# A change to a kernel

A Trainium2 kernel in Tile for eight cores. Each change is traced through the code before it is run; then its result is given, and at the end why.

## The inputs

From the reference program:

~~~python
D_MODEL = 1024
BATCH = 1
SEQ = 512
DEPTH = 2
GRID_W = 64
CTX_LEN = 256
N_MIXERS = 2
RET_HEADS = 4
RET_QK_DIM = D_MODEL // RET_HEADS
RET_V_DIM = 2 * D_MODEL // RET_HEADS
RET_CHUNK = 128
ROPE_BASE = 10000.0
NA_HEADS = 16
NA_HEAD_DIM = D_MODEL // NA_HEADS
NA_MAX_KH = 8
NA_KW = 16
FFN_DIM = 2816
CONV_W = 3
NORM_EPS = 1e-6
kernel_name = "hybrid_retention_natten_convffn_dit"
_drawn_inputs = setup_float32
def setup_float32(seed: int = 0) -> dict:
    key = jax.random.key(0)
    ks = jax.random.split(key, 24)
    f32 = jnp.float32
    n_ret = (DEPTH + 1) // 2
    n_na = DEPTH // 2
    kh = min(NA_MAX_KH, SEQ // GRID_W)
    nrm = lambda k, shape, fan_in: jax.random.normal(k, shape, f32) * fan_in ** -0.5
    hk = RET_HEADS * RET_QK_DIM
    hv = RET_HEADS * RET_V_DIM
    dlog0 = jnp.asarray(np.log(-np.log(1.0 - 2.0 ** (-5.0 - np.arange(RET_HEADS)))).astype(np.float32))
    return {
        "x": jax.random.normal(ks[0], (BATCH, SEQ, D_MODEL), f32),
        "c": jax.random.normal(ks[1], (BATCH, D_MODEL), f32),
        "ctx": jax.random.normal(ks[2], (BATCH, CTX_LEN, D_MODEL), f32),
        "c_ctx": jax.random.normal(ks[3], (D_MODEL,), f32),
        "ada_w": nrm(ks[4], (DEPTH, D_MODEL, 6 * D_MODEL), D_MODEL),
        "ada_b": 0.02 * jax.random.normal(ks[5], (DEPTH, 6 * D_MODEL), f32),
        "norm1_w": 1.0 + 0.02 * jax.random.normal(ks[6], (DEPTH, D_MODEL), f32),
        "norm2_w": 1.0 + 0.02 * jax.random.normal(ks[7], (DEPTH, D_MODEL), f32),
        "ret_w_in": nrm(ks[8], (n_ret, D_MODEL, 2 * hk + 2 * hv), D_MODEL),
        "ret_decay_fwd": dlog0[None] + 0.01 * jax.random.normal(ks[9], (n_ret, RET_HEADS), f32),
        "ret_decay_bwd": dlog0[None] + 0.01 * jax.random.normal(ks[10], (n_ret, RET_HEADS), f32),
        "ret_w_out": nrm(ks[11], (n_ret, hv, D_MODEL), hv),
        "na_w_qkv": nrm(ks[12], (n_na, D_MODEL, 3 * D_MODEL), D_MODEL),
        "na_rpb": 0.02 * jax.random.normal(ks[13], (n_na, NA_HEADS, 2 * kh - 1, 2 * NA_KW - 1), f32),
        "na_w_out": nrm(ks[14], (n_na, D_MODEL, D_MODEL), D_MODEL),
        "ffn_w_up": nrm(ks[15], (DEPTH, D_MODEL, 2 * FFN_DIM), D_MODEL),
        "ffn_conv_w": nrm(ks[16], (DEPTH, CONV_W, 2 * FFN_DIM), CONV_W),
        "ffn_conv_b": 0.02 * jax.random.normal(ks[17], (DEPTH, 2 * FFN_DIM), f32),
        "ffn_w_down": nrm(ks[18], (DEPTH, FFN_DIM, D_MODEL), FFN_DIM),
        "final_norm_w": 1.0 + 0.02 * jax.random.normal(ks[19], (D_MODEL,), f32),
    }
def setup_float32(seed=0):
    import zlib
    import numpy as np
    out = dict(_drawn_inputs(seed))
    spreads = {}
    factors = {'norm1_w': 2.852,
     'norm2_w': 3.109,
     'na_rpb': 49.229,
     'ffn_conv_b': 3.662,
     'final_norm_w': 7.915}
    for name, (base, spread) in spreads.items():
        noise = np.random.default_rng([zlib.crc32(name.encode()), seed]).standard_normal(out[name].shape)
        drawn = base * np.exp(spread * noise) if base else spread * noise
        out[name] = __import__('jax').numpy.asarray(drawn.astype(out[name].dtype))
    for name, factor in factors.items():
        out[name] = (out[name] * factor).astype(out[name].dtype)
    return out
def setup_inputs():
    return {k: jnp.asarray(v).astype(jnp.bfloat16) for k, v in setup_float32(0).items()}
~~~

## The kernel

This version passes the check below. Parts that the changes do not touch are left out, as marked.

~~~python
from collections import deque
from contextlib import ExitStack
import ml_dtypes
import numpy as np
import concourse.bass as bass
from concourse import mybir
from concourse.libnrt import PhysicalAddress, get_dma_mask_from_physical, logical_to_physical_core_id
BF = mybir.dt.bfloat16
F32 = mybir.dt.float32
ALU = mybir.AluOpType
ACT = mybir.ActivationFunctionType
AX = mybir.AxisListType
EPS = 1e-6
ALL = [list(range(8))]
WM = [128, 128, 96]
NWROW = [0, 2, 1, 3]
KOFF = [0, 64, 192, 256]
NVAR = [0, 1, 1, 2]
def input_shard_spec():
    return {
        "ret_decay_fwd": (None, ("core_a", "core_b")),
        "ret_decay_bwd": (None, ("core_a", "core_b")),
    }
def _consts():
# ... lines 25 to 39 left out
    pair64 = (p[:, None] % 64 == p[None, :] % 64).astype(np.float32)
    pair32 = (p[:, None] % 32 == p[None, :] % 32).astype(np.float32)
# ... lines 42 to 63 left out
    return cb, mk, cf32, np.tile(rope, (4, 1))
def kernel(tc, ins, outs):
    nc = tc.nc
    V, S, G, PE = nc.vector, nc.scalar, nc.gpsimd, nc.tensor
# ... lines 68 to 73 left out
    scr = nc.dram_tensor("rpb_scr", [2, 8, 64, 8], BF)
    gscr = nc.dram_tensor("gate_scr", [6, 1024], F32)
    def ld(o, i):
        return nc.sync.dma_start(out=o, in_=i)
    def after(d, i):
        tc.add_manual_dep(d.ins, i.ins.name, mybir.DependencyInfo(
            mybir.DependencyClass.Sync, mybir.DependencyReason.DATA), reason="pace loads")
        return d
    pend = deque()
    bulk = []
    def pace(i, n=1):
        for _ in range(n):
            if pend:
                d = after(pend.popleft()(), i)
                if len(bulk) > 1:
                    after(d, bulk[-2])
                bulk.append(d)
    es = ExitStack()
    with es:
        K = es.enter_context(tc.sbuf_pool(name="keep", bufs=1))
        W = es.enter_context(tc.sbuf_pool(name="wts", bufs=1))
        PS = es.enter_context(tc.psum_pool(name="ps", bufs=1))
        def mmp(nm="mm"):
            return PS.tile([128, 512], F32, name=nm, tag="mm", bufs=5)
        def tpp(shape, dt=BF, nm="tp"):
            return PS.tile(shape, dt, name=nm, tag="tp", bufs=2)
        def warm(p, n):
            for _ in range(n):
                PE.matmul(p[:, 0:512], ident, masks[:, 0:512], start=True, stop=True)
        def smp(shape, nm="sm"):
            return PS.tile(shape, F32, name=nm, tag="sm", bufs=1)
        cb = K.tile([128, 416], BF, name="cb")
        pairb = K.tile([128, 256], BF, name="pairb")
        ident, ropep, bperm, bsel = cb[:, 0:128], cb[:, 128:256], cb[:, 256:384], cb[:, 384:416]
        cf = K.tile([128, 6], F32, name="cf")
        sq32 = K.tile([128, 384], F32, name="sq32")
        off, cfw, cbw, mhalf = cf[:, 0:1], cf[:, 1:3], cf[:, 3:5], cf[:, 5:6]
        id32, pair64, pair32 = sq32[:, 0:128], sq32[:, 128:256], sq32[:, 256:384]
        nwT = K.tile([128, 32], F32, name="nwT")
        cwT = K.tile([128, 6, 8], F32, name="cwT")
        gs1 = K.tile([128, 8, 4], F32, name="gs1")
        gs2 = K.tile([128, 8, 20], F32, name="gs2")
        Am = [K.tile([128, 8, 2], F32, name=f"Am{i}") for i in range(4)]
        Bm = [K.tile([128, 8, 2], F32, name=f"Bm{i}") for i in range(4)]
        GL = K.tile([128, 4, 512], F32, name="GL")
        GC = K.tile([128, 2, 256], F32, name="GC")
        wf = K.tile([128, 512], BF, name="wf")
        bias = K.tile([128, 2, 3, 256], BF, name="bias")
        xl = K.tile([128, 512], BF, name="xl")
        xc = K.tile([128, 256], BF, name="xc")
        onesb = K.tile([128, 1], BF, name="onesb")
        ssl_g = K.tile([64, 8], F32, name="ssl_g")
        ssc_g = K.tile([32, 8], F32, name="ssc_g")
        gol_g = [K.tile([128, 8, 64], BF, name=f"gol_g{f}") for f in range(2)]
        goc_g = K.tile([128, 8, 2, 32], BF, name="goc_g")
        hgl = K.tile([128, 4, 8, 128], BF, name="hgl")
        hgc = K.tile([128, 8, 256], BF, name="hgc")
        act_l = [K.tile([128, 8, 64], BF, name=f"act_l{m}") for m in range(3)]
        act_c = [K.tile([128, 8, 32], BF, name=f"act_c{m}") for m in range(3)]
        ol_g = K.tile([128, 8, 64], BF, name="ol_g")
        hgc4 = hgc[:].rearrange("p R (k t) -> p R k t", k=8)
        def hl(k):
            return hgl[:, k // 2, :, (k % 2) * 64:(k % 2) * 64 + 64]
        ada = W.tile([128, 2, 8, 768], BF, name="ada", tag="slotB")
        w_in = W.tile([128, 8, 3, 256], BF, name="w_in", tag="slotD")
        wout0 = W.tile([128, 16, 1024], BF, name="wout0", tag="slotA1")
        up0 = W.tile([128, 8, 2, 352], BF, name="up0", tag="up")
        qkv = W.tile([128, 8, 3, 128], BF, name="qkv")
        shared = [t[:] for t in (gs1, gs2, ssl_g, ssc_g, *gol_g, goc_g, hgl, hgc, *act_l, *act_c, ol_g)]
        cc = es.enter_context(tc.collective(replica_groups=ALL, shared_outs=shared, sems=38))
        nsem = [0]
        def bcast(o, i, repeat=None, rearrange=None):
            s = cc.sems[nsem[0]]
            nsem[0] += 1
            inc = cc.remote_dma_broadcast_einops(o, i, remote_sem=s, repeat=repeat, rearrange=rearrange)
            cc.wait_inc(s, inc, acquire=[o])
        P1 = ExitStack()
        E = P1.enter_context(tc.sbuf_pool(name="early", bufs=1))
        hT = [E.tile([128, 768], BF, name=f"hT{k}") for k in range(8)]
        adA = E.tile([4, 128], BF, name="adA")
        adB = E.tile([8, 128], BF, name="adB")
        cw = E.tile([8, 704], BF, name="cw")
        masks = K.tile([128, 768], BF, name="masks")
        rp = E.tile([30, 31], BF, name="rp")
        nw = E.tile([32, 128], BF, name="nw")
        dlog = E.tile([128, 2], BF, name="dlog")
        gr = E.tile([128, 6, 8], F32, name="gr")
        grT = E.tile([48, 128], F32, name="grT")
        m1 = E.tile([128, 4], F32, name="m1")
        m2 = E.tile([128, 20], F32, name="m2")
        wsb = E.tile([31, 2, 8, 8], BF, name="wsb")
        zt = E.tile([17, 128], BF, name="zt")
        V.memset(onesb[:], 1.0)
        V.memset(zt[:], 0.0)
        scv = E.tile([128, 8, 4], BF, name="scv")
        Dl = E.tile([128, 896], BF, name="Dl")
        Dc = E.tile([128, 384], BF, name="Dc")
        Cl = E.tile([128, 2, 512], BF, name="Cl")
        rr = K.tile([128, 8], F32, name="rr")
        cvec = E.tile([128, 2, 8], BF, name="cvec")
# ... lines 174 to 179 left out
        for t in range(6):
            xx = W.tile([128, 1024], BF, name=f"x{t}", tag=f"slotC{t}")
# ... lines 182 to 195 left out
        rof = E.tile([128, 144], F32, name="rof")
# ... lines 197 to 199 left out
        MS = ExitStack()
        MS.enter_context(tc.manual_schedule(engines={mybir.EngineType.DVE, mybir.EngineType.PE, mybir.EngineType.Activation, mybir.EngineType.Pool}))
        dummy = K.tile([128, 1], F32, name="dummy")
        S.activation(dummy[:], onesb[:], ACT.Exp)
        th = E.tile([128, 2, 8], F32, name="th")
# ... lines 205 to 207 left out
        slo = scv[:, :, 2:4].rearrange("p k v -> p v k")
        V.tensor_scalar(shi, th[:], 0.5, None, ALU.mult)
        V.scalar_tensor_tensor(slo, th[:], 0.5, shi, ALU.mult, ALU.subtract)
        def mk_ab(i, sh, sc):
            r = NWROW[i] * 8
            V.scalar_tensor_tensor(Am[i][:], sc, 1.0, nwT[:, r:r + 8].unsqueeze(2).broadcast_to([128, 8, 2]), ALU.add, ALU.mult)
            V.tensor_copy(Bm[i][:], sh)
        last_ev = [None, None]
        ss0 = E.tile([128, 6], F32, name="ss0")
        ms0 = E.tile([128, 6], F32, name="ms0")
        rs0 = E.tile([128, 6], F32, name="rs0")
        junk = E.tile([128, 1024], BF, name="junk", tag="pt4")
        junk2 = E.tile([128, 1024], BF, name="junk2", tag="sgl")
        dgs = {}
        def stats(pr):
            t = 2 * pr
            S.activation(junk[:], xt[t][:], ACT.Square, accum_out=ss0[:, t:t + 1])
            t += 1
            if pr == 2:
                S.activation(junk[:], xt[t][:], ACT.Square, accum_out=ss0[:, t:t + 1])
            else:
                V.tensor_tensor_reduce(junk2[:], xt[t][:], xt[t][:], 1.0, 0.0, ALU.mult, ALU.add, ss0[:, t:t + 1])
            a = slice(2 * pr, 2 * pr + 2)
            V.tensor_scalar(ms0[:, a], ss0[:, a], 1.0 / 1024, EPS, ALU.mult, ALU.add)
            G.tensor_tensor(rs0[:, a], ms0[:, a], mhalf.broadcast_to([128, 2]), ALU.pow)
        def diags(pr):
            for t in (2 * pr, 2 * pr + 1):
                d = E.tile([128, 128], BF, name="dg", bufs=4)
                V.tensor_scalar(d[:], ident, rs0[:, t:t + 1], None, ALU.mult)
                dgs[t] = d
        def evac(pr):
            v = 0 if pr < 2 else 1
            for k2 in range(4):
                ps = mmp()
                for kk in range(2):
                    k = 2 * k2 + kk
                    for u in range(2):
                        t = 2 * pr + u
                        PE.matmul(ps[:, kk * 256 + u * 128:kk * 256 + u * 128 + 128], xt[t][:, k * 128:(k + 1) * 128], dgs[t][:],
                                  start=True, stop=True)
                for kk in range(2):
                    k = 2 * k2 + kk
                    o, i = hT[k][:, pr * 256:(pr + 1) * 256], ps[:, kk * 256:(kk + 1) * 256]
                    if k2 % 2 == 0:
                        last_ev[0] = V.tensor_scalar(o, i, Am[0][:, k, v:v + 1], Bm[0][:, k, v:v + 1], ALU.mult, ALU.add)
                    else:
                        last_ev[1] = S.activation(o, i, ACT.Identity, scale=Am[0][:, k, v:v + 1], bias=Bm[0][:, k, v:v + 1])
        def ada_tile(ps, l, j):
            for k in range(8):
                PE.matmul(ps, ada[:, l, k, j * 128:(j + 1) * 128], scv[:, k, :], start=(k == 0), stop=False)
            if j < 2:
                b, n, i = adA, 4, l * 2 + j
            else:
                b, n, i = adB, 8, (l * 2 + j - 2 if j < 4 else 4 + 2 * l + j - 4)
            return PE.matmul(ps, b[:], bsel[0:n, 4 * i:4 * i + 4], start=False, stop=True)
        def fold(o, ps, n):
            return V.tensor_reduce(o.rearrange("p (j v) -> p j v", v=2), ps.rearrange("p (j s v) -> p j v s", s=2, v=2), AX.X, ALU.add)
        stats(0)
        pa = smp([128, 8])
        for j in range(2):
            ada_tile(pa[:, 4 * j:4 * j + 4], 0, j)
# ... lines 269 to 271 left out
        TI = []
        for i in range(2):
            T1 = E.tile([128, 448], F32, name="T1", bufs=2)
            G.iota(T1[:].rearrange("p (a b) -> p a b", b=8), [[1, 56], [64, 8]], base=-48 + 56 * i, channel_multiplier=0,
                   allow_small_or_imprecise_dtypes=True)
            TI.append(T1)
        Tc = E.tile([128, 384], F32, name="Tc", tag="o2")
        G.iota(Tc[:], [[1, 384]], base=-128, channel_multiplier=-1, allow_small_or_imprecise_dtypes=True)
        pn = tpp([128, 32])
        PE.transpose(pn[:], nw[:], ident[0:32, 0:32])
# ... lines 282 to 299 left out
        for k in range(0, 16, 2):
            pend.append(lambda k=k: ld(wout0[:, k:k + 2], wo[:, k:k + 2]))
        def q_up(t, l):
            u = ins["ffn_w_up"][l].rearrange("(k p) n -> p k n", p=128)
            for h in range(2):
                pend.append(lambda h=h: ld(t[:, :, h], u[:, :, bass.ds(pid * 352 + h * 2816, 352)]))
        def q_down(tl, l, lo, hi, step=2):
            d = ins["ffn_w_down"][l].rearrange("(R f) n -> R f n", f=352)
            for i in range(lo, hi, step):
                m, R = i // 8, i % 8
                pend.append(lambda i=i, m=m, R=R: ld(tl(i, step)[0:WM[m]], d[R:R + step, m * 128:m * 128 + WM[m], :].rearrange("R p n -> p R n")))
        q_up(up0, 0)
        qv = ins["na_w_qkv"][0].rearrange("(k p) n -> p k n", p=128)
        wd0a = W.tile([128, 8, 1024], BF, name="wd0a", tag="slotA2")
# ... lines 314 to 322 left out
        for t, o in ((rco, 0), (rsi, 1)):
            G.tensor_tensor(t.rearrange("p (c r) -> p c r", r=8), rof[:, 8 * o:8 * o + 8].unsqueeze(1).broadcast_to([128, 64, 8]),
                            rof[:, 16 + 64 * o:80 + 64 * o].unsqueeze(2).broadcast_to([128, 64, 8]), ALU.mult)
        def decay_scalars():
            nl = E.tile([128, 2], F32, name="nl")
            S.activation(nl[:], dlog[:], ACT.Exp)
            lfb = E.tile([128, 2], F32, name="lfb")
            V.tensor_scalar(lfb[:], nl[:], -1.0, None, ALU.mult)
            bfw = E.tile([128, 2], F32, name="bfw")
            bbw = E.tile([128, 2], F32, name="bbw")
            bo = E.tile([128, 2], F32, name="bo")
            V.tensor_scalar(bfw[:], cfw, lfb[:, 0:1], None, ALU.mult)
            V.tensor_scalar(bbw[:], cbw, lfb[:, 1:2], None, ALU.mult)
            V.tensor_scalar(bo[:, 0:1], off, lfb[:, 0:1], None, ALU.mult)
            V.tensor_scalar(bo[:, 1:2], off, nl[:, 1:2], None, ALU.mult)
            return nl, lfb, bfw, bbw, bo
        def two_sided(dst, t, n, o):
            a = E.tile([128, 512], F32, name="da", tag="ga")
            b = E.tile([128, 512], F32, name="db", tag="gb")
            if o:
                V.tensor_scalar(a[:, 0:n], t[:, 0:n], lfb[:, 0:1], bo[:, 0:1], ALU.mult, ALU.add)
                V.tensor_scalar(b[:, 0:n], t[:, 0:n], nl[:, 1:2], bo[:, 1:2], ALU.mult, ALU.add)
            else:
                V.tensor_scalar(a[:, 0:n], t[:, 0:n], lfb[:, 0:1], None, ALU.mult)
                V.tensor_scalar(b[:, 0:n], t[:, 0:n], nl[:, 1:2], None, ALU.mult)
            V.tensor_tensor(a[:, 0:n], a[:, 0:n], b[:, 0:n], ALU.min)
            S.activation(dst, a[:, 0:n], ACT.Exp)
        def cross(jb):
            a = E.tile([128, 512], F32, name="da", tag="ga")
            b = E.tile([128, 512], F32, name="db", tag="gb")
            S.activation(a[:], Ti[:], ACT.Exp, scale=lfb[:, 0:1], bias=bfw[:, jb:jb + 1])
            S.activation(b[:], Ti[:], ACT.Exp, scale=nl[:, 1:2], bias=bbw[:, jb:jb + 1])
            V.tensor_tensor(Cl[:, jb], a[:], b[:], ALU.add)
        qk = [W.tile([128, 768], BF, name=f"qk{m}", tag=f"slotC{m}") for m in range(2)]
        qkt = hgl[:].rearrange("p a R t -> p (a R t)")
        def qk_part(m, p, c, h):
            for k in range(8):
                i = PE.matmul(p, w_in[:, k, 0, m * 128:(m + 1) * 128], hT[k][:, c:h], start=(k == 0), stop=(k == 7))
            return i
        def qk_mm(m, n):
# ... lines 363 to 375 left out
            pc = mmp()
            pace(i, n)
            raw = E.tile([128, 512], BF, name="raw", bufs=2)
            S.activation(raw[:], pl[:], ACT.Identity)
            qk_part(m, pc[:, 0:256], 512, 768)
            S.activation(qk[m][:, 512:768], pc[:, 0:256], ACT.Identity)
            return pl, raw
        def rope_of(m, pl, raw):
            pr = mmp()
            PE.matmul(pr[:], ropep, raw[:], start=True, stop=True)
            t1 = E.tile([128, 512], F32, name="t1", tag="ga")
            t2 = E.tile([128, 512], F32, name="t2", tag="gb")
            V.tensor_tensor(t1[:], pl[:], rco, ALU.mult)
            V.tensor_tensor(t2[:], pr[:], rsi, ALU.mult)
            V.tensor_tensor(qk[m][:, 0:512], t1[:], t2[:], ALU.add)
        vt = E.tile([128, 6, 256], BF, name="vt")
        def v_mm(t):
            pv = mmp()
            for k in range(8):
                i = PE.matmul(pv[:, 0:256], hT[k][:, t * 128:(t + 1) * 128], w_in[:, k, 1], start=(k == 0), stop=(k == 7))
            S.activation(vt[:, t], pv[:, 0:256], ACT.Identity)
            if t < 4:
                pace(i, 1 + t // 3)
        def small_loads():
            def gl(o, i):
                return after(gld(out=o, in_=i), gs1_sent)
# ... lines 402 to 412 left out
            for h in range(2):
                gl(wf[h * 64:(h + 1) * 64], ins["final_norm_w"][h * 512:(h + 1) * 512].unsqueeze(0).broadcast_to([64, 512]))
        Ti = E.tile([128, 512], F32, name="Ti", tag="pt4")
        G.iota(Ti[:].rearrange("p (a b) -> p a b", b=8), [[1, 64], [64, 8]], base=0, channel_multiplier=0,
               allow_small_or_imprecise_dtypes=True)
        scal = []
        prev = qk_mm(0, 2)
        nl, lfb, bfw, bbw, bo = scal
        two_sided(Dl[:, 0:448], TI[0], 448, True)
        two_sided(Dl[:, 448:896], TI[1], 448, True)
        cur = qk_mm(1, 2)
        rope_of(0, *prev)
# ... lines 425 to 433 left out
        cc.wait_inc(qs, 32, acquire=[qkt[:, 0:1536]])
        pa2 = smp([128, 40])
        mods = [(0, 2), (0, 3), (1, 0), (1, 1), (1, 2), (1, 3), (0, 4), (0, 5), (1, 4), (1, 5)]
        todo = [lambda: cross(0), lambda: cross(1), lambda: two_sided(Dc[:], Tc, 384, False), lambda: None, lambda: None]
        for t in range(1, 6):
            v_mm(t)
# ... lines 440 to 451 left out
        wd0b = W.tile([128, 12, 1024], BF, name="wd0b", tag="slotB")
        q_down(lambda i, n: wd0b[:, i - 8:i - 8 + n], 0, 8, 20)
        PT2 = [W.tile([128, 2, 512], BF, name=f"PT{i}", tag=f"slotC{4 + i}") for i in range(2)]
        PT2.append(E.tile([128, 2, 512], BF, name="PT4", tag="pt4"))
        PT = [PT2[i // 2][:, i % 2] for i in range(6)]
        PTc = E.tile([128, 2, 256], BF, name="PTc")
        sgl = E.tile([128, 2, 512], BF, name="sgl", tag="sgl")
        sgc = E.tile([128, 2, 256], BF, name="sgc")
        QD, KD = (qk[0][:], qkt[:, 0:768]), (qk[1][:], qkt[:, 768:1536])
        def scores(jb):
            ps = mmp()
            for d in range(2):
                i = PE.matmul(ps[:], KD[d][:, jb * 128:(jb + 1) * 128], QD[d][:, 0:512], start=(d == 0), stop=(d == 1))
            D = Dl[:, 384 - 128 * jb:896 - 128 * jb] if jb < 4 else Cl[:, jb - 4]
            V.scalar_tensor_tensor(PT[jb], ps[:], 0.0625, D, ALU.mult, ALU.mult)
            return i
        def gate(m, o, c0, c1):
            pl = mmp()
            for k in range(8):
                i = PE.matmul(pl[:, 0:c1 - c0], w_in[:, k, 2, m * 128:(m + 1) * 128], hT[k][:, c0:c1], start=(k == 0), stop=(k == 7))
            S.activation(o[:, m], pl[:, 0:c1 - c0], ACT.Silu)
            return i
# ... lines 474 to 480 left out
        for i, o in ((1, 0), (2, 4), (3, 8)):
            t = K.tile([128, 16, 2], F32, name=f"adt{i}")
            V.tensor_copy(t[:].rearrange("p (R j) v -> p R j v", j=2), gs2[:, :, o:o + 4].rearrange("p R (j v) -> p R j v", v=2))
            mk_ab(i, t[:, 0:8], t[:, 8:16])
        for i, o, v in ((0, 12, 0), (1, 12, 0), (2, 16, 0), (3, 16, 0), (4, 12, 1), (5, 12, 1)):
            V.tensor_copy(gr[:, i].rearrange("p (R j) -> p R j", j=2),
                          gs2[:, 4 * (i % 2):4 * (i % 2) + 4, o:o + 4].rearrange("p R (j v) -> p R j v", v=2)[:, :, :, v])
        def gate_loads(gates, i=None):
            for t, row, g in gates:
                n = 512 if row < 4 else 256
                q = 1024 // n
                p = 128 // q
                for a in range(q):
                    d = nc.sync.dma_start(out=t[a * p:(a + 1) * p, g], in_=gscr[row, a * n:(a + 1) * n].unsqueeze(0).broadcast_to([p, n]))
                    if i is not None:
                        after(d, i)
        go = [E.tile([128, 512], BF, name=f"go{f}", tag="ga" if f == 0 else "gb") for f in range(2)]
        o2 = E.tile([128, 2, 768], BF, name="o2", tag="o2")
        pss = smp([64, 16])
        sss = E.tile([64, 16], F32, name="sss")
        for ft in range(2):
            pl = mmp()
            for jb in range(6):
                i = PE.matmul(pl[:], vt[:, jb, ft * 128:(ft + 1) * 128], PT[jb], start=(jb == 0), stop=(jb == 5))
            V.tensor_tensor(go[ft][:], pl[:], sgl[:, ft], ALU.mult)
            S.activation(o2[:, ft, 0:512], pl[:], ACT.Square)
            bcast(gol_g[ft][:], go[ft][:], rearrange="R p (S t) -> S p R t")
            if ft == 0:
                pg = tpp([48, 128], F32)
                PE.transpose(pg[:], gr[:].rearrange("p a b -> p (a b)"), id32)
# ... lines 511 to 517 left out
        def ctx_scores(jb):
            ps = mmp()
            for d in range(2):
                PE.matmul(ps[:, 0:256], KD[d][:, 512 + jb * 128:512 + (jb + 1) * 128], QD[d][:, 512:768], start=(d == 0), stop=(d == 1))
            V.scalar_tensor_tensor(PTc[:, jb], ps[:, 0:256], 0.0625, Dc[:, 128 - 128 * jb:384 - 128 * jb], ALU.mult, ALU.mult)
        ctx_scores(0)
        ctx_scores(1)
        wp = mmp()
        warm(wp, 2)
        for r in range(8):
            for ft in range(2):
                PE.matmul(pss[:, r:r + 1], o2[:, ft, r * 64:(r + 1) * 64], onesb[:], start=(ft == 0), stop=(ft == 1))
        V.tensor_copy(sss[:, 0:8], pss[:, 0:8])
        bcast(ssl_g[:], sss[:, 0:8], rearrange="R p S -> S p R")
        pace(cc.last_trigger, 2)
        for m in range(2):
            gate(m, sgc, 512, 768)
        goc = E.tile([128, 2, 256], BF, name="goc")
        for ft in range(2):
            pc = mmp()
            for jb in range(2):
                PE.matmul(pc[:, 0:256], vt[:, 4 + jb, ft * 128:(ft + 1) * 128], PTc[:, jb], start=(jb == 0), stop=(jb == 1))
            V.tensor_tensor(goc[:, ft], pc[:, 0:256], sgc[:, ft], ALU.mult)
            S.activation(o2[:, ft, 512:768], pc[:, 0:256], ACT.Square)
        bcast(goc_g[:], goc[:], rearrange="R p f (S t) -> S p R f t")
        for h in range(2):
            V.tensor_copy(cwT[:, 3 * h:3 * h + 2], pcw[:, 3 * h:3 * h + 2])
            V.tensor_copy(cwT[0:96, 3 * h + 2], pcw[0:96, 3 * h + 2])
        def send_ssc():
            for r in range(8):
                for ft in range(2):
                    PE.matmul(pss[0:32, 8 + r:9 + r], o2[:, ft, 512 + r * 32:512 + (r + 1) * 32], onesb[:], start=(ft == 0), stop=(ft == 1))
            V.tensor_copy(sss[0:32, 8:16], pss[0:32, 8:16])
            bcast(ssc_g[:], sss[0:32, 8:16], rearrange="R p S -> S p R")
        send_ssc()
        P1.close()
        X = es.enter_context(tc.sbuf_pool(name="xst", bufs=1, reuse_waits="tile"))
        yl = X.tile([128, 512], F32, name="yl")
        yc = X.tile([128, 256], F32, name="yc")
        x1l = X.tile([128, 512], F32, name="x1l", tag="xl", bufs=2)
        x1c = X.tile([128, 256], F32, name="x1c", tag="xc", bufs=2)
        sqs = [K.tile([128, 2], F32, name=f"sq{i}") for i in range(8)]
        jkl = K.tile([128, 512], BF, name="jkl")
        LAT = (0, 512, 64, 2, pair64, "l")
        CTX = (1, 256, 32, 4, pair32, "c")
        wd0c = [W.tile([128, 1024], BF, name=f"wd0c{i}", tag=f"slotC{i}") for i in range(4)]
        q_down(lambda i, n: wd0c[i - 20][:].unsqueeze(1), 0, 20, 24, 1)
        def wd0(i):
            return wd0a[:, i] if i < 8 else wd0b[:, i - 8] if i < 20 else wd0c[i - 20][:]
        for j in range(3):
            pend.append(lambda j=j: ld(qkv[:, :, j], qv[:, :, bass.ds(pid * 128 + j * 1024, 128)]))
        naout = W.tile([128, 8, 1024], BF, name="naout", tag="slotD")
        nov = ins["na_w_out"][0].rearrange("(k p) n -> p k n", p=128)
        for k in range(0, 8, 2):
            pend.append(lambda k=k: ld(naout[:, k:k + 2], nov[:, k:k + 2]))
        def parts(st):
            return [slice(0, 320), slice(320, 512)] if st[0] == 0 else [slice(0, 256)]
        def add_sq(st, o, y, x, sq):
            for c in parts(st):
                V.tensor_tensor(o[:, c], y[:, c], x[:, c], ALU.add)
            for s, c in enumerate(parts(st)):
                if s == 0:
                    S.activation(jkl[:, c], o[:, c], ACT.Square, accum_out=sq[:, 0:1])
                else:
                    V.tensor_tensor_reduce(jkl[:, c], o[:, c], o[:, c], 1.0, 0.0, ALU.mult, ALU.add, sq[:, 1:2])
        def op_rstd(st, g):
            i = st[0]
            pd = smp([128, 8])
            PE.matmul(pd[:], (pair64[0:64], pair32[0:32])[i], g[:], start=True, stop=True)
            ts = X.tile([128, 4], F32, name=f"ts{i}")
            V.tensor_reduce(ts[:], pd[:].rearrange("p (h v) -> p h v", v=2), AX.X, ALU.add)
            V.tensor_scalar(ts[:], ts[:], 1.0 / 512, EPS, ALU.mult, ALU.add)
            G.tensor_tensor(rr[:, 4 * i:4 * i + 4], ts[:], mhalf.broadcast_to([128, 4]), ALU.pow)
        def op_mm(st, h, p, npace):
            i, w, nt, q, _, _ = st
            for kk in range(4):
                R, ft = 2 * h + kk % 2, kk // 2
                for c in range(q):
                    lhs = gol_g[ft][:, R] if i == 0 else goc_g[:, R, ft]
                    mm = PE.matmul(p[c * nt:(c + 1) * nt, 0:w], lhs, wout0[:, 2 * R + ft, c * w:(c + 1) * w],
                                   start=(kk == 0), stop=(kk == 3), tile_position=(0, nt * c))
            pace(mm, npace)
        def op_acc(st, h, p, y, G1, x0, x1, sq):
            i, w, nt, q, _, _ = st
            r = rr[:, 4 * i + h:4 * i + h + 1]
            if h == 0:
                V.tensor_scalar(y[:], p[:, 0:w], r, None, ALU.mult)
            elif h < 3:
                V.scalar_tensor_tensor(y[:], p[:, 0:w], r, y[:], ALU.mult, ALU.add)
            if h == 2:
                V.tensor_tensor(y[:], y[:], G1, ALU.mult)
                V.tensor_tensor(x1[:], y[:], x0[:], ALU.add)
            if h == 3:
                for c in parts(st):
                    V.scalar_tensor_tensor(y[:, c], p[:, c], r, G1[:, c], ALU.mult, ALU.mult)
                add_sq(st, x1, y, x1, sq)
        def resid(st, py, Gx, x, sq):
            _, w, _, _, _, nm = st
            t = X.tile([128, w], F32, name="rt" + nm, tag="rt" + nm)
            xn = X.tile([128, w], F32, name="x" + nm, tag="x" + nm, bufs=2)
            for c in parts(st):
                V.tensor_tensor(t[:, c], py[:, c], Gx[:, c], ALU.mult)
            add_sq(st, xn, t, x, sq)
            return xn
        def rstd(st, sq, wp=None, wn=(0, 0, 0)):
            _, _, _, _, pair, nm = st
            p = smp([128, 1])
            ns = len(parts(st))
            for s in range(ns):
                warm(wp, wn[s])
                PE.matmul(p[:], pair, sq[:, s:s + 1], start=(s == 0), stop=(s == ns - 1))
            warm(wp, wn[2])
            ms = X.tile([128, 1], F32, name="ms" + nm, tag="ms" + nm)
            V.tensor_scalar(ms[:], p[:], 1.0 / 1024, EPS, ALU.mult, ALU.add)
            rs = X.tile([128, 1], F32, name="rs" + nm, tag="rs" + nm)
            G.tensor_tensor(rs[:], ms[:], mhalf, ALU.pow)
            return rs
        def send_norm(st, x, rs, i, hook=None):
            v, n, nt, q, _, nm = st
            nb = n // 128
            dg = X.tile([128, 128], F32, name="dg" + nm, tag="dg" + nm)
            V.tensor_scalar(dg[:], id32, rs[:], None, ALU.mult)
            if hook:
                hook()
            pts = [tpp([128, nb // 2, 128], F32) for _ in range(2)]
            for b in range(nb):
                PE.matmul(pts[b % 2][:, b // 2], x[:, b * 128:(b + 1) * 128], dg[:], start=True, stop=True)
            ng, nk = (4, 2) if v == 0 else (2, 4)
            for g in range(ng):
                hs = X.tile([128, nk, nt], BF, name=f"hs{nm}{g}", tag=f"hs{nm}{g}")
                for kk in range(nk):
                    k = g * nk + kk
                    b, part = k % nb, k // nb
                    src = pts[b % 2][:, b // 2, part * nt:(part + 1) * nt]
                    if b % 2 == 0:
                        V.tensor_scalar(hs[:, kk], src, Am[i][:, k, v:v + 1], Bm[i][:, k, v:v + 1], ALU.mult, ALU.add)
                    else:
                        S.activation(hs[:, kk], src, ACT.Identity, scale=Am[i][:, k, v:v + 1], bias=Bm[i][:, k, v:v + 1])
                dst = hgl[:, g] if v == 0 else hgc[:, :, g * 128:(g + 1) * 128]
                bcast(dst, hs[:].rearrange("p k t -> p (k t)"), repeat="R p f -> S p R f")
        warm(wp, 6)
        op_rstd(LAT, ssl_g)
        pl4 = [mmp() for _ in range(4)]
        for h in range(4):
            op_mm(LAT, h, pl4[h], 1)
            op_acc(LAT, h, pl4[h], yl, GL[:, 0], xl, x1l, sqs[0])
        pc4 = [mmp() for _ in range(4)]
        op_mm(CTX, 0, pc4[0], 1)
        op_mm(CTX, 1, pc4[1], 0)
        rs = rstd(LAT, sqs[0], pc4[2], (4, 1, 0))
        op_mm(CTX, 2, pc4[2], 0)
        op_rstd(CTX, ssc_g)
        warm(pc4[3], 2)
        send_norm(LAT, x1l, rs, 1)
        op_mm(CTX, 3, pc4[3], 0)
        for h in range(4):
            op_acc(CTX, h, pc4[h], yc, GC[:, 0], xc, x1c, sqs[1])
        def up_pair(up, m, pls, js=range(4)):
            for j in js if m == 0 else (0,):
                for h in range(2):
                    for k in (2 * j, 2 * j + 1) if m == 0 else range(8):
                        i = PE.matmul(pls[h][0:WM[m]], up[:, k, h, m * 128:m * 128 + WM[m]], hl(k), start=(k == 0), stop=(k == 7))
            return i
        pls = [mmp(), mmp()]
        warm(pls[0], 5)
        up_pair(up0, 0, pls, (0, 1))
        rs = rstd(CTX, sqs[1])
        up_i = up_pair(up0, 0, pls, (2, 3))
        send_norm(CTX, x1c, rs, 1)
        def up_lat_post(T, l, m, pls):
            wm = WM[m]
            ts = []
            for h in range(2):
                cwv = cwT[0:wm, 3 * h + m]
                t = T.tile([128, 512], F32, name=f"cv{h}", bufs=2)
                S.activation(t[0:wm], pls[h][0:wm], ACT.Identity, scale=cwv[:, 3 * l + 1:3 * l + 2], bias=cwv[:, 6 + l:7 + l])
                ts.append(t)
            tb = T.tile([128, 512], BF, name="tb", bufs=2)
            def tap(h, d0, d1, s0, j, o=None):
                o = o or ts[h]
                cwv = cwT[0:wm, 3 * h + m]
                V.scalar_tensor_tensor(o[0:wm, d0:d1], pls[h][0:wm, s0:s0 + d1 - d0], cwv[:, 3 * l + j:3 * l + j + 1],
                                       ts[h][0:wm, d0:d1], ALU.mult, ALU.add)
            def left(h):
                tap(h, 1, 8, 504, 0)
                tap(h, 8, 512, 0, 0)
            def right(h):
                o = tb if h else None
                tap(h, 0, 504, 8, 2, o)
                tap(h, 504, 511, 1, 2, o)
# ... lines 708 to 711 left out
            else:
                left(1)
                right(0)
            G.tensor_copy(tb[0:wm, 511:512], ts[1][0:wm, 511:512])
            right(1)
            sa = T.tile([128, 512], BF, name="sa", bufs=2)
            S.activation(sa[0:wm], ts[0][0:wm], ACT.Silu)
            a = T.tile([128, 512], BF, name=f"act{m}")
            V.tensor_tensor(a[0:wm], sa[0:wm], tb[0:wm], ALU.mult)
            bcast(act_l[m][0:wm], a[0:wm], rearrange="R p (S t) -> S p R t")
        def up_ctx_mm(up, m):
            wm = WM[m]
            pc = mmp()
            for h in range(2):
                for k in range(8):
                    i = PE.matmul(pc[0:wm, h * 256:(h + 1) * 256], up[:, k, h, m * 128:m * 128 + wm], hgc4[:, :, k, :], start=(k == 0), stop=(k == 7))
            return pc, i
        def up_ctx_a(T, l, m, pc):
            wm = WM[m]
            t = T.tile([128, 2, 256], F32, name="cvc", bufs=2)
            for h in range(2):
                cwv = cwT[0:wm, 3 * h + m]
                S.activation(t[0:wm, h], pc[0:wm, h * 256:(h + 1) * 256], ACT.Identity, scale=cwv[:, 3 * l + 1:3 * l + 2], bias=cwv[:, 6 + l:7 + l])
            return t
        def up_ctx_b(l, m, pc, t, h):
            wm = WM[m]
            cwv = cwT[0:wm, 3 * h + m]
            for d0, d1, s0, j in ((1, 256, 0, 0), (0, 255, 1, 2)):
                V.scalar_tensor_tensor(t[0:wm, h, d0:d1], pc[0:wm, h * 256 + s0:h * 256 + s0 + 255], cwv[:, 3 * l + j:3 * l + j + 1],
                                       t[0:wm, h, d0:d1], ALU.mult, ALU.add)
        def up_ctx_post2(T, m, t):
            wm = WM[m]
            sa = T.tile([128, 256], BF, name="sac", bufs=2)
            S.activation(sa[0:wm], t[0:wm, 0], ACT.Silu)
            a = T.tile([128, 256], BF, name=f"actc{m}")
            V.tensor_tensor(a[0:wm], sa[0:wm], t[0:wm, 1], ALU.mult)
            bcast(act_c[m][0:wm], a[0:wm], rearrange="R p (S t) -> S p R t")
        def up_ctx_post(T, l, m, pc):
            t = up_ctx_a(T, l, m, pc)
            for h in range(2):
                up_ctx_b(l, m, pc, t, h)
            up_ctx_post2(T, m, t)
        def down(st, wd, acts, p, ms=(0, 1, 2)):
            i, w, nt, q, _, _ = st
            for m in ms:
                wm = WM[m]
                for R in range(8):
                    for c in range(q):
                        mm = PE.matmul(p[c * nt:(c + 1) * nt, 0:w], acts[m][0:wm, R], wd(m * 8 + R)[0:wm, c * w:(c + 1) * w],
                                       start=(m == 0 and R == 0), stop=(m == 2 and R == 7), tile_position=(0, nt * c))
                if i == 0:
                    pace(mm, 1)
            return p
        for h in range(2):
            for v in range(3):
                G.tensor_tensor(bias[:, h, v], bias[:, h, v], masks[:, v * 256:(v + 1) * 256], ALU.add)
        FX = ExitStack()
        T = FX.enter_context(tc.sbuf_pool(name="ffn0", bufs=1, reuse_waits="tile"))
        for m in range(3):
            if m:
                pls = [mmp(), mmp()]
                up_i = up_pair(up0, m, pls)
            pace(up_i, 3)
            if m == 1:
                gate_loads(((GL, 1, 1), (GC, 5, 1), (GL, 2, 2), (GL, 3, 3)), up_i)
            up_lat_post(T, 0, m, pls)
        pc0, up_i = up_ctx_mm(up0, 0)
        py = mmp()
        down(LAT, wd0, act_l, py, (0, 1))
        pc1, up_i = up_ctx_mm(up0, 1)
        up_ctx_post(T, 0, 0, pc0)
        down(LAT, wd0, act_l, py, (2,))
        up_ctx_post(T, 0, 1, pc1)
        x2l = resid(LAT, py, GL[:, 1], x1l, sqs[2])
        pc2, up_i = up_ctx_mm(up0, 2)
        up1 = W.tile([128, 8, 2, 352], BF, name="up1", tag="up")
        q_up(up1, 1)
        pace(up_i, 2)
        pyc = mmp()
        rs = rstd(LAT, sqs[2], pyc, (1, 1, 5))
        t2 = up_ctx_a(T, 0, 2, pc2)
        send_norm(LAT, x2l, rs, 2, lambda: up_ctx_b(0, 2, pc2, t2, 0))
        up_ctx_b(0, 2, pc2, t2, 1)
        up_ctx_post2(T, 2, t2)
        wd1a = W.tile([128, 16, 1024], BF, name="wd1a", tag="slotA1")
        q_down(lambda i, n: wd1a[:, i:i + n], 1, 0, 16)
        wd1b = W.tile([128, 8, 1024], BF, name="wd1b", tag="slotA2")
        q_down(lambda i, n: wd1b[:, i - 16:i - 16 + n], 1, 16, 24)
        def wd1(i):
            return wd1a[:, i] if i < 16 else wd1b[:, i - 16]
        FX.close()
        AX_ = ExitStack()
        T = AX_.enter_context(tc.sbuf_pool(name="att", bufs=1, reuse_waits="tile"))
        S.activation(dummy[:], onesb[:], ACT.Exp)
        qT = T.tile([128, 512], BF, name="qT")
        kT = T.tile([128, 768], BF, name="kT")
        vT = T.tile([128, 768], BF, name="vT")
        def proj(j, lat, p=None, k0=0, k1=8, n=0):
            p = p or mmp()
            w = 512 if lat else 256
            for k in range(k0, k1):
                i = PE.matmul(p[:, 0:w], qkv[:, k, j], hl(k) if lat else hgc4[:, :, k, :], start=(k == 0), stop=(k == 7))
            pace(i, n)
            return p[:, 0:w]
        down(CTX, wd0, act_c, pyc, (0, 1))
        pqk = [mmp(), mmp()]
        warm(pqk[0], 3)
        for j in range(4):
            for a in range(2):
                proj(a, True, pqk[a], 2 * j, 2 * j + 2, n=(1 if j == 2 else 0))
            if j == 1:
                down(CTX, wd0, act_c, pyc, (2,))
        x2c = resid(CTX, pyc, GC[:, 1], x1c, sqs[3])
        S.activation(qT[:], pqk[0][:], ACT.Identity, scale=0.125)
        pv = mmp()
        proj(2, True, pv, 0, 5)
        rs = rstd(CTX, sqs[3])
        proj(2, True, pv, 5, 8)
        send_norm(CTX, x2c, rs, 2)
        V.tensor_copy(kT[:, 0:512], pqk[1][:])
        S.activation(vT[:, 0:512], pv[:], ACT.Identity)
        vv = T.tile([128, 9, 128], BF, name="vv")
        VOFF = [64 * c for c in range(7)] + [512, 640]
        def vtrans(c0, c1):
            ptv = tpp([128, c1 - c0, 128])
            for c in range(c0, c1):
                i = PE.transpose(ptv[:, c - c0], vT[:, VOFF[c]:VOFF[c] + 128], ident)
            V.tensor_copy(vv[:, c0:c1], ptv[:])
            pace(i, 3 if c0 == 0 else 1)
        pkc = mmp()
        warm(pkc, 4)
        vtrans(0, 7)
        warm(pkc, 2)
        proj(1, False, pkc)
        V.tensor_copy(kT[:, 512:768], pkc[:, 0:256])
        pvc = mmp()
        proj(2, False, pvc, 0, 4)
        oT = T.tile([128, 512], BF, name="oT")
        po = smp([128, 512])
        units = [(b, h) for b in range(4) for h in range(2)]
        soft = {}
        AW = (1, 2, 2, 1, 0, 0, 0, 0, 0, 0, 0, 0)
        def att_scores(u, ps):
            b, h = units[u]
            hs = slice(64 * h, 64 * h + 64)
            qs = qT[hs, b * 128:(b + 1) * 128]
            PE.matmul(ps[:, 0:256], bperm, bias[:, h, NVAR[b]], start=True, stop=False)
            PE.matmul(ps[:, 0:256], qs, kT[hs, KOFF[b]:KOFF[b] + 256], start=False, stop=True)
            i = PE.matmul(ps[:, 256:512], qs, kT[hs, 512:768], start=True, stop=True)
            pace(i)
            soft[u] = ps
        def att_max(u):
            ps = soft[u]
            nm = T.tile([128, 1], F32, name="nm", bufs=3)
            V.tensor_reduce(nm[:], ps[:], AX.X, ALU.max, negate=True)
            pe = T.tile([128, 512], BF, name="pe", bufs=3)
            sm = T.tile([128, 1], F32, name="smx", bufs=3)
            S.activation(pe[:], ps[:], ACT.Exp, bias=nm[:], accum_out=sm[:])
            soft[u] = (pe, sm)
        def att_norm(u):
            pe, sm = soft[u]
            rc = T.tile([128, 1], F32, name="rc", bufs=3)
            V.reciprocal(rc[:], sm[:])
            pn2 = T.tile([128, 512], BF, name="pn2", bufs=3)
            V.tensor_scalar(pn2[:], pe[:], rc[:], None, ALU.mult)
            soft[u] = pn2
        def att_trans(u):
            pn2 = soft[u]
            ptp = tpp([128, 4, 128])
            for i in range(4):
                PE.transpose(ptp[:, i], pn2[:, i * 128:(i + 1) * 128], ident)
            soft[u] = ptp
        def att_copy(u):
            pts = T.tile([128, 4, 128], BF, name="pts", bufs=3)
            if u in (1, 6, 7):
                V.tensor_copy(pts[:], soft[u][:])
            else:
                S.activation(pts[:], soft[u][:], ACT.Identity)
            soft[u] = pts
        def att_pv(u):
            pts = soft.pop(u)
            b, h = units[u]
            hs = slice(64 * h, 64 * h + 64)
            c0 = KOFF[b] // 64
            for i, c in enumerate((c0, c0 + 2, 7, 8)):
                PE.matmul(po[hs, b * 128:(b + 1) * 128], vv[:, c, hs], pts[:, i], start=(i == 0), stop=(i == 3))
        def oT_copy(b):
            V.tensor_copy(oT[:, b * 128:(b + 1) * 128], po[:, b * 128:(b + 1) * 128])
        att_scores(0, mmp())
        proj(2, False, pvc, 4, 8)
        S.activation(vT[:, 512:768], pvc[:, 0:256], ACT.Identity)
        ps = mmp()
        for i in range(12):
# ... lines 905 to 919 left out
            if 0 <= i - 4 < 8:
                att_pv(i - 4)
            warm(ps, AW[i])
        oT_copy(3)
        S.activation(dummy[:], onesb[:], ACT.Silu)
        bcast(ol_g[:], oT[:], rearrange="R p (S t) -> S p R t")
        py = ps
        warm(py, 8)
        for R in range(8):
            for nh in range(2):
                mm = PE.matmul(py[nh * 64:(nh + 1) * 64, :], ol_g[:, R], naout[:, R, nh * 512:(nh + 1) * 512], start=(R == 0), stop=(R == 7))
        pace(mm, 99)
        AX_.close()
        x3l = resid(LAT, py, GL[:, 2], x2l, sqs[4])
        pls = [mmp(), mmp()]
        rs = rstd(LAT, sqs[4], pls[0], (6, 1, 5))
        send_norm(LAT, x3l, rs, 3)
        warm(pls[0], 8)
        FX = ExitStack()
        T = FX.enter_context(tc.sbuf_pool(name="ffn1", bufs=1, reuse_waits="tile"))
        for m in range(3):
# ... lines 941 to 943 left out
            up_lat_post(T, 1, m, pls)
        py = down(LAT, wd1, act_l, mmp())
        x4l = resid(LAT, py, GL[:, 3], x3l, sqs[5])
        FX.close()
        rs = rstd(LAT, sqs[5])
        fin = X.tile([128, 512], BF, name="fin")
        fgs = []
# ... lines 951 to 974 left out
~~~

## The check

Each version is built for the chip and then run in the instruction-level simulator with its race detector on. The run must end, and the outputs must be finite and agree with the reference within bounds. A version can fail by a data race, a semaphore race, a deadlock, NaN or inf, wrong values, a read of memory that it has not written, or a refusal by the build. The simulator fills memory that was never written with NaN and refuses most reads of bytes that still belong to an earlier tile. Tile gives a tile its slot at its first write; tiles of one tag take their slots in the order in which the code first writes them, while other ready work may be reordered; a deadlock over slots is found when the kernel is built.

## Change 1, to the kernel above

~~~diff
--- before.py
+++ after.py
@@ -549,6 +549,29 @@
                     PE.matmul(pss[0:32, 8 + r:9 + r], o2[:, ft, 512 + r * 32:512 + (r + 1) * 32], onesb[:], start=(ft == 0), stop=(ft == 1))
             V.tensor_copy(sss[0:32, 8:16], pss[0:32, 8:16])
             bcast(ssc_g[:], sss[0:32, 8:16], rearrange="R p S -> S p R")
+        LAT = (0, 512, 64, 2, pair64, "l")
+        CTX = (1, 256, 32, 4, pair32, "c")
+        def op_rstd(st, g):
+            i = st[0]
+            pd = smp([128, 8]) if i else mmp()[:, 0:8]
+            PE.matmul(pd[:], (pair64[0:64], pair32[0:32])[i], g[:], start=True, stop=True)
+            ts = K.tile([128, 4], F32, name=f"ts{i}")
+            V.tensor_reduce(ts[:], pd[:].rearrange("p (h v) -> p h v", v=2), AX.X, ALU.add)
+            V.tensor_scalar(ts[:], ts[:], 1.0 / 512, EPS, ALU.mult, ALU.add)
+            G.tensor_tensor(rr[:, 4 * i:4 * i + 4], ts[:], mhalf.broadcast_to([128, 4]), ALU.pow)
+        def op_mm(st, h, p, npace):
+            i, w, nt, q, _, _ = st
+            for kk in range(4):
+                R, ft = 2 * h + kk % 2, kk // 2
+                for c in range(q):
+                    lhs = gol_g[ft][:, R] if i == 0 else goc_g[:, R, ft]
+                    mm = PE.matmul(p[c * nt:(c + 1) * nt, 0:w], lhs, wout0[:, 2 * R + ft, c * w:(c + 1) * w],
+                                   start=(kk == 0), stop=(kk == 3), tile_position=(0, nt * c))
+            pace(mm, npace)
+        pl4 = [mmp() for _ in range(4)]
+        op_mm(LAT, 0, pl4[0], 1)
+        op_rstd(LAT, ssl_g)
+        op_mm(LAT, 1, pl4[1], 1)
         send_ssc()
         P1.close()
         X = es.enter_context(tc.sbuf_pool(name="xst", bufs=1, reuse_waits="tile"))
@@ -558,8 +581,6 @@
         x1c = X.tile([128, 256], F32, name="x1c", tag="xc", bufs=2)
         sqs = [K.tile([128, 2], F32, name=f"sq{i}") for i in range(8)]
         jkl = K.tile([128, 512], BF, name="jkl")
-        LAT = (0, 512, 64, 2, pair64, "l")
-        CTX = (1, 256, 32, 4, pair32, "c")
         wd0c = [W.tile([128, 1024], BF, name=f"wd0c{i}", tag=f"slotC{i}") for i in range(4)]
         q_down(lambda i, n: wd0c[i - 20][:].unsqueeze(1), 0, 20, 24, 1)
         def wd0(i):
@@ -580,28 +601,14 @@
                     S.activation(jkl[:, c], o[:, c], ACT.Square, accum_out=sq[:, 0:1])
                 else:
                     V.tensor_tensor_reduce(jkl[:, c], o[:, c], o[:, c], 1.0, 0.0, ALU.mult, ALU.add, sq[:, 1:2])
-        def op_rstd(st, g):
-            i = st[0]
-            pd = smp([128, 8])
-            PE.matmul(pd[:], (pair64[0:64], pair32[0:32])[i], g[:], start=True, stop=True)
-            ts = X.tile([128, 4], F32, name=f"ts{i}")
-            V.tensor_reduce(ts[:], pd[:].rearrange("p (h v) -> p h v", v=2), AX.X, ALU.add)
-            V.tensor_scalar(ts[:], ts[:], 1.0 / 512, EPS, ALU.mult, ALU.add)
-            G.tensor_tensor(rr[:, 4 * i:4 * i + 4], ts[:], mhalf.broadcast_to([128, 4]), ALU.pow)
-        def op_mm(st, h, p, npace):
-            i, w, nt, q, _, _ = st
-            for kk in range(4):
-                R, ft = 2 * h + kk % 2, kk // 2
-                for c in range(q):
-                    lhs = gol_g[ft][:, R] if i == 0 else goc_g[:, R, ft]
-                    mm = PE.matmul(p[c * nt:(c + 1) * nt, 0:w], lhs, wout0[:, 2 * R + ft, c * w:(c + 1) * w],
-                                   start=(kk == 0), stop=(kk == 3), tile_position=(0, nt * c))
-            pace(mm, npace)
         def op_acc(st, h, p, y, G1, x0, x1, sq):
             i, w, nt, q, _, _ = st
             r = rr[:, 4 * i + h:4 * i + h + 1]
             if h == 0:
-                V.tensor_scalar(y[:], p[:, 0:w], r, None, ALU.mult)
+                if i == 0:
+                    S.activation(y[:], p[:, 0:w], ACT.Identity, scale=r)
+                else:
+                    V.tensor_scalar(y[:], p[:, 0:w], r, None, ALU.mult)
             elif h < 3:
                 V.scalar_tensor_tensor(y[:], p[:, 0:w], r, y[:], ALU.mult, ALU.add)
             if h == 2:
@@ -655,11 +662,9 @@
                         S.activation(hs[:, kk], src, ACT.Identity, scale=Am[i][:, k, v:v + 1], bias=Bm[i][:, k, v:v + 1])
                 dst = hgl[:, g] if v == 0 else hgc[:, :, g * 128:(g + 1) * 128]
                 bcast(dst, hs[:].rearrange("p k t -> p (k t)"), repeat="R p f -> S p R f")
-        warm(wp, 6)
-        op_rstd(LAT, ssl_g)
-        pl4 = [mmp() for _ in range(4)]
         for h in range(4):
-            op_mm(LAT, h, pl4[h], 1)
+            if h > 1:
+                op_mm(LAT, h, pl4[h], 1)
             op_acc(LAT, h, pl4[h], yl, GL[:, 0], xl, x1l, sqs[0])
         pc4 = [mmp() for _ in range(4)]
         op_mm(CTX, 0, pc4[0], 1)
~~~

### Trace

1. Hunks in order.
 - Hunk 1: after the definition of `send_ssc`, adds `LAT`, `CTX`, `op_rstd`, `op_mm`, `pl4`, then the calls `op_mm(LAT, 0)`, `op_rstd(LAT, ssl_g)` and `op_mm(LAT, 1)`, all before `send_ssc()` and `P1.close()`. In `op_rstd`, `pd` comes from `mmp()` for LAT (tag "mm") and from `smp` for CTX; `ts` moves from pool `X` to `K`.
 - Hunk 2: removes the later `LAT`/`CTX`.
 - Hunk 3: removes the later two functions; `op_acc` at h=0 uses ScalarE for LAT.
 - Hunk 4: removes `warm(wp, 6)`, the old `op_rstd` call and the old `pl4`; the loop calls `op_mm` only for h > 1.

2. Names. The moved code reads `pair64`, `pair32`, `rr`, `mhalf`, `gol_g`, `goc_g`, `wout0` and `ssl_g`, all made at the top or in the early phase. `X` does not exist yet at the new call, but `ts` is now `K.tile([128, 4], F32, name=f"ts{i}")` and `K` is open. `K` also serves tiles made after `X` opens (`sqs`, `jkl`), so `ts1` has a home. `K` gains two 16-byte rows per partition and `X` loses them, which is small.

3. Is `pd[:]` legal when `pd` is `mmp()[:, 0:8]`? It is a view sliced again, as `ident[0:32, 0:32]` slices `ident`, itself `cb[:, 0:128]`. The shape is [128, 8]; the rearrange to `p h v` gives [128, 4, 2], reduced over v into [128, 4]. The matmul has K=64 (`pair64[0:64]`, `ssl_g` of 64 partitions), M=128, N=8, in fp32. Both the shapes and the operands hold.

4. Tag "sm" has one slot. `pss = smp([64, 16])` is live until `V.tensor_copy(sss[0:32, 8:16], pss[0:32, 8:16])` in `send_ssc`. Would LAT's `pd` wait for that slot while PE stands in front of the matmuls that finish `pss`? That would be a cycle, but the LAT branch takes `mmp()`. CTX's `pd` is first written after `send_ssc` and after the one-column tile of `rstd(LAT, ...)`, which its VectorE read frees. No cycle arises on "sm".

5. Tag "mm" has five slots. First writes from `wp` onward:
 - `wp`, two gate tiles, two `pc` tiles: five.
 - then `pl4[0]`, `pd`, `pl4[1]`, `pl4[2]`, `pl4[3]`: five more.
 - then `pc4[0]` to `pc4[3]`, then the two `pls`.

 `wp` is free after `warm(wp, 2)`, since its later use is gone. The gate tiles are freed by the Silu reads; each `pc` by the product into `goc` and the Square into `o2`, all earlier in code. `pl4[0]` stays live until `op_acc` h=0, beside `pd`, `pl4[1]`, `pl4[2]`, `pl4[3]`: exactly five, so none needs a sixth. `pl4[2]` and `pl4[3]` wait only on the older readers.

6. `pc4[0]` needs one of `pl4[0]` or `pd` back. `pd` is released by `V.tensor_reduce(ts...)`; `pl4[0]` by the ScalarE `op_acc`, which needs `rr` and `yl`, neither of which depends on `pc4`. `pc4[1]` to `pc4[3]` follow on the releases of `pl4[0]`, `pl4[1]` and `pl4[2]`, whose `op_acc` calls stand earlier. A middle trip: h=2 reads `pl4[2]` and then `GL[:, 0]` and `xl`, as before. The last, h=3, feeds `sqs[0]`, which `rstd(LAT)` needs. Each wait points backward in code.

7. Can the cores wait for each other? PE is on manual order and now stalls on `gol_g` and `ssl_g` before the `ssc` sums. The sends of `go`, `sss[:, 0:8]` and `goc` all stand earlier in code and none needs an `ssc` value. So each core delivers what the others' `op_mm` and `op_rstd` wait for before it can stall. `send_ssc` is later, and only `op_rstd(CTX, ssc_g)` reads the `ssc_g` that it sends. If Pool or VectorE stalls on `ssl_g` at the pow or reduce, the same argument holds. Closed by the position of `bcast(ssl_g[:], sss[:, 0:8], ...)` above the new calls.

8. Semaphores. `bcast` takes `cc.sems[nsem[0]]` in call order. The order of the `bcast` calls is unchanged and none is added, so each core keeps the same index for each transfer.

9. Who writes `hgl` when a peer may still read `qkt`? `qkt` is a view of `hgl`, read by `scores` and `ctx_scores`. The LAT `send_norm` overwrites peers' `hgl`. Its values depend on `rr`, hence on `ssl_g` from all cores; each core's `pss` sums stand after `ctx_scores(1)` on PE, and the Trainium skill's TensorE page says matmuls start and complete in program order. The chain from `ssl_g` to `rr` to `send_norm` is preserved by the move.

10. `pace`. `op_mm(LAT, 0)` and `op_mm(LAT, 1)` now pop two loads before the appends of `wd0c`, `qkv` and `naout`. Is `wout0` loaded when read? No `pace` stood between the new and old places, so h=0 and h=1 see the same number of earlier pops. Had `pend` been empty, two pops would be lost. From h=2 to before `down(LAT, ..., (2,))` there are 2 + 1 + 9 + 2 = 14 pops, and only the four `wd0c` loads would then be needed; three `qkv` loads would be covered too. If it was not empty, FIFO order and counts agree with the old ones. Lines 282 to 322 hide some appends, but both cases close. A popped load waits for an `op_mm` matmul, which does not wait for that load.

11. `rr[:, 0:4]` is written by Pool from `ts` in SBUF, not PSUM, so GpSimd touches no PSUM. `op_acc` reads it afterwards. CTX writes columns 4 to 7, so the bytes are disjoint.

12. New ACT form: `S.activation(y[:], p[:, 0:w], ACT.Identity, scale=r)`. ScalarE may read PSUM and write fp32 SBUF, and the Trainium skill's ScalarE page gives `func(scale * in + bias)` with scale as a [128, 1] pointer. `r` is fp32 [128, 1]. The result is p·r, as before. The next `op_acc` on VectorE reads `yl`, a cross-engine dependency through the tile, which Tile tracks. `yl` lies in the pool opened after `P1.close()`; its first writer is now ScalarE, and its reuse waits concern early tiles read by instructions that no longer depend on anything later.

13. Neighbours on PE: `pl4[0]`, `pd` and `pl4[1]` are separate banks from `pss`, so a `start=True` clears no open group. `pss` groups each finish their column before the next starts. The column tiles of `op_mm` write quadrants 0–1 and 2–3 of one bank, independent groups under the PSUM page's rule. The removed `warm(wp, 6)` wrote values nobody reads.

14. Weighing. The riskiest new access is LAT's `pd` while `pss` is live; `else mmp()[:, 0:8]` closes it, and the five-slot count in steps 5 and 6 closes its consequence. The ScalarE `yl` write is closed by the operand rules and Tile's dependency. No fault was found, and the forecast is that the check is met; the remaining doubt lies in the omitted lines and collective details.

Verdict before the run: it passes the check (chance of passing: 91 in 100).

### Result

The version passed the check.

## Why change 1 passed

A near version deadlocked:

~~~text
concourse.bass_interp.DeadlockException: Deadlock detected!
Tile sm_1137 (needed by I-1138, InstMatmult from kernel.py::557) is waiting for a slot of tag 'sm' (without tag= or offset=, a tile's tag is its name) of pool 'ps' (bufs=1); all of that tag's slots are held by sm_1014.
If the tiles on a line above must be live at the same time, raise bufs= for their tag or give some of them another tag.
Core 0, ins I-1140, InstTensorReduce from kernel.py::559 deadlocked waiting for instruction I-1138, InstMatmult from kernel.py::557 to complete in instruction I-1140
[cut]
~~~

From that version to this one:

~~~diff
--- before.py
+++ after.py
@@ -554,5 +554,5 @@
         def op_rstd(st, g):
             i = st[0]
-            pd = smp([128, 8])
+            pd = smp([128, 8]) if i else mmp()[:, 0:8]
             PE.matmul(pd[:], (pair64[0:64], pair32[0:32])[i], g[:], start=True, stop=True)
             ts = K.tile([128, 4], F32, name=f"ts{i}")
~~~

The change pulls `op_rstd(LAT, ssl_g)` in front of `send_ssc()`, while `pss = smp([64, 16])` still holds the only slot of tag "sm". `pss` is released only after `V.tensor_copy(sss[0:32, 8:16], pss[0:32, 8:16])`, and that copy reads sums which `send_ssc` issues later on PE, an engine under `manual_schedule`. A LAT `pd` on "sm" would therefore stand on PE ahead of the matmuls that free its slot.

The line that keeps it right is `pd = smp([128, 8]) if i else mmp()[:, 0:8]`: LAT takes a slot of "mm" (`bufs=5`), and only CTX, called after `send_ssc`, uses "sm".

The near version differs only there, with `pd = smp([128, 8])`. Its message says `sm_1137`, needed by an `InstMatmult`, waits for tag 'sm' of pool 'ps' (bufs=1), held by `sm_1014`; by the code that is `pss`, the "sm" tile written before that matmul and still read after it. The `InstTensorReduce` then waits for that matmul. The rule, one slot per buffer of a tag until the last use of its tile, write or read, is done, comes from the code's `bufs=1` and the message.

On "mm", the four `pl4` tiles and `pd` make five, and `pc4[0]` needs only the reduce or the first `op_acc`, neither of which waits for `pc4`.

On a chip. No chip run of this version is shown, and a pass in the simulator leaves that open.

The trace in hindsight. The forecast was right. Step 4 decided it: it asked about the "sm" cycle and closed it with the line that the near version lacks; steps 5 and 6 closed the price paid on "mm".

Step 13 is loose: `op_mm` "column tiles" in "quadrants 0–1 and 2–3 of one bank" fits LAT only; CTX has q = 4 and nt = 32, one quadrant each. Its conclusion holds for both.

Recounted: five tiles from `wp` to the second `pc`, five from `pl4[0]` to `pl4[3]` with `pd`, and 14 pops in step 10 (2 + 1 + 9 + 2) all stand.

Step 10 rests partly on left-out appends. The pass settles the slot order on "mm" when the kernel is built and, for the simulator, the ScalarE write of `yl`.

To carry over. When a block that takes a PSUM tile is moved ahead of the last matmuls or reads of another tile of the same one-slot tag, check on the manually ordered engine whether the new first write stands before the work that frees the slot; if the tile goes to another tag, count that tag's live tiles too.
